# A change to a kernel

A Trainium2 kernel in Tile for eight cores. Each change is traced through the code before it is run; then its result is given, and at the end why.

## The inputs

From the reference program:

~~~python
D_MODEL = 1024
BATCH = 1
SEQ = 512
DEPTH = 1
CHUNK = 64
CONV_CH = D_MODEL
CONV_K = 31
D_INNER = 2 * D_MODEL
HEAD_DIM = 64
N_HEADS = D_INNER // HEAD_DIM
N_GROUPS = 8
HEADS_PER_GROUP = N_HEADS // N_GROUPS
D_STATE = 128
SSM_CONV_K = 4
XBC_CH = D_INNER + 2 * N_GROUPS * D_STATE
FFN_HIDDEN = ((8 * D_MODEL // 3 + 255) // 256) * 256
RMS_EPS = 1e-6
LN_EPS = 1e-5
OFF_Z = 2 * CONV_CH
OFF_XBC = OFF_Z + D_INNER
OFF_DT = OFF_XBC + XBC_CH
OFF_GATE = OFF_DT + N_HEADS
IN_COLS = OFF_GATE + 2 * D_MODEL
kernel_name = "hybrid_conformer_ssd_block"
_drawn_inputs = setup_float32
def setup_float32(seed: int = 0) -> dict:
    key = jax.random.key(0)
    ks = jax.random.split(key, 24)
    f32 = jnp.float32
    def nrm(k, shape, scale):
        return jax.random.normal(k, shape, f32) * scale
    def gain(k, n):
        return 1.0 + 0.05 * jax.random.normal(k, (DEPTH, n), f32)
    u = jax.random.uniform(ks[13], (DEPTH, N_HEADS), f32)
    dt0 = jnp.exp(u * (math.log(0.1) - math.log(1e-3)) + math.log(1e-3))
    dt_bias = dt0 + jnp.log(-jnp.expm1(-dt0))
    a_log = jnp.log(jax.random.uniform(ks[14], (DEPTH, N_HEADS), f32, 1.0, 16.0))
    return {
        "x": nrm(ks[0], (BATCH, SEQ, D_MODEL), 1.0),
        "mix_pre_g": gain(ks[1], D_MODEL),
        "w_in": nrm(ks[2], (DEPTH, D_MODEL, IN_COLS), D_MODEL ** -0.5),
        "gate_b": nrm(ks[3], (DEPTH, 2 * D_MODEL), 0.02),
        "glu_b": nrm(ks[4], (DEPTH, 2 * CONV_CH), 0.02),
        "conv_dw_w": nrm(ks[5], (DEPTH, CONV_K, CONV_CH), CONV_K ** -0.5),
        "conv_dw_b": nrm(ks[6], (DEPTH, CONV_CH), 0.02),
        "conv_ln_g": gain(ks[7], CONV_CH),
        "conv_ln_b": nrm(ks[8], (DEPTH, CONV_CH), 0.02),
        "conv_pw_w": nrm(ks[9], (DEPTH, CONV_CH, D_MODEL), CONV_CH ** -0.5),
        "conv_pw_b": nrm(ks[10], (DEPTH, D_MODEL), 0.02),
        "ssm_conv_w": nrm(ks[11], (DEPTH, SSM_CONV_K, XBC_CH), SSM_CONV_K ** -0.5),
        "ssm_conv_b": nrm(ks[12], (DEPTH, XBC_CH), 0.02),
        "dt_bias": dt_bias,
        "a_log": a_log,
        "d_skip": 1.0 + 0.1 * jax.random.normal(ks[15], (DEPTH, N_HEADS), f32),
        "ssm_norm_g": gain(ks[16], D_INNER),
        "ssm_out_w": nrm(ks[17], (DEPTH, D_INNER, D_MODEL), D_INNER ** -0.5),
        "w_out": nrm(ks[18], (DEPTH, D_MODEL, D_MODEL), D_MODEL ** -0.5),
        "mix_post_g": gain(ks[19], D_MODEL),
        "ffn_pre_g": gain(ks[20], D_MODEL),
        "w_gate_up": nrm(ks[21], (DEPTH, D_MODEL, 2 * FFN_HIDDEN), D_MODEL ** -0.5),
        "w_down": nrm(ks[22], (DEPTH, FFN_HIDDEN, D_MODEL), FFN_HIDDEN ** -0.5),
        "ffn_post_g": gain(ks[23], D_MODEL),
    }
def setup_float32(seed=0):
    import zlib
    import numpy as np
    out = dict(_drawn_inputs(seed))
    spreads = {}
    factors = {'gate_b': 8.0,
     'glu_b': 5.604,
     'conv_dw_b': 3.211,
     'conv_ln_b': 6.83,
     'conv_pw_b': 4.181,
     'ssm_conv_b': 2.961}
    for name, (base, spread) in spreads.items():
        noise = np.random.default_rng([zlib.crc32(name.encode()), seed]).standard_normal(out[name].shape)
        drawn = base * np.exp(spread * noise) if base else spread * noise
        out[name] = jnp.asarray(drawn.astype(out[name].dtype))
    for name, factor in factors.items():
        out[name] = (out[name] * factor).astype(out[name].dtype)
    return out
def setup_inputs():
    return {k: jnp.asarray(v).astype(jnp.bfloat16) for k, v in setup_float32(0).items()}
~~~

## The kernel

This version passes the check below.

~~~python
import math
from concourse import mybir, bass
BF = mybir.dt.bfloat16
F32 = mybir.dt.float32
AF = mybir.ActivationFunctionType
ALU = mybir.AluOpType
CORES = ("core_a", "core_b", "hbm")
G = [list(range(8))]
D = 1024
HID = 352
OFF_Z, OFF_XBC, OFF_DT, OFF_GATE = 2048, 4096, 8192, 8224
def input_shard_spec():
    return {
        "x": (None, CORES, None),
        "conv_dw_w": (None, None, CORES),
        "conv_dw_b": (None, CORES),
        "dt_bias": (None, CORES),
        "a_log": (None, CORES),
        "d_skip": (None, CORES),
        "ssm_norm_g": (None, CORES),
        "w_down": (None, CORES, None),
    }
def kernel(tc, ins, outs):
    nc = tc.nc
    pe, dve, act, pool, sp = nc.tensor, nc.vector, nc.scalar, nc.gpsimd, nc.sync
    pid = sp.partition_id()
    out = outs[0]
    w_in = ins["w_in"][0]
    def kpn(ap):
        return ap.rearrange("(k p) n -> p k n", p=128)
    ET = mybir.EngineType
    SYNC = mybir.DependencyInfo(mybir.DependencyClass.Sync, mybir.DependencyReason.DATA)
    def after(load, trig):
        tc.add_manual_dep(load.ins, trig.ins.name, SYNC, reason="send first")
    with (
        tc.sbuf_pool(name="sb", bufs=1) as sb,
        tc.psum_pool(name="ps", bufs=1) as ps,
        tc.manual_schedule(engines={ET.PE, ET.Activation, ET.Pool, ET.SP, ET.DVE}),
    ):
        def acc(shape=(128, 512), dt=F32, name="acc"):
            return ps.tile(list(shape), dt, name=name, tag="acc", bufs=2)
        def cv(shape=(128, 512), dt=F32, name="cv"):
            return ps.tile(list(shape), dt, name=name, tag="cv", bufs=4)
        def ms(shape=(128, 512), dt=F32, name="ms"):
            return ps.tile(list(shape), dt, name=name, tag="ms", bufs=2)
        def T(shape, dt, name, tag=None):
            return sb.tile(list(shape), dt, name=name, tag=tag or name)
        act.preload_act_table_set("natural_log_exp_and_others")
        xs = T([64, D], BF, "xs")
        act.dma_start(out=xs[:], in_=ins["x"][0])
        vec = T([48, 128], BF, "vec")
        VEC = ["mix_pre_g", "conv_ln_g", "conv_ln_b", "mix_post_g", "ffn_pre_g", "ffn_post_g"]
        act.dma_start(out=vec[0:8, :], in_=ins["mix_pre_g"][0].rearrange("(k p) -> k p", p=128))
        wa = sb.tile([128, 8, 1024], BF, name="wa", tag="wa")
        wx = wa[:, :, 0:512]
        wz = wa[:, :, 512:768]
        wglu = wa[:, :, 768:1024].rearrange("p k (q c) -> p k q c", q=2)
        wdt = T([128, 8, 32], BF, "wdt")
        sp.dma_start(out=wz, in_=kpn(w_in[:, bass.ds(pid * 256 + OFF_Z, 256)]))
        ident = T([128, 128], BF, "ident")
        tri = T([128, 128], BF, "tri")
        trg = T([128, 128], BF, "trg")
        ones = T([128, 512], BF, "ones")
        omean = T([128, 128], BF, "omean")
        epsr = T([128, 1], F32, "epsr")
        epsl = T([128, 1], F32, "epsl")
        dve.memset(ones[:], 1.0)
        dve.memset(wdt[:], 0.0)
        sp.dma_start(out=wdt[:, :, 0:4], in_=kpn(w_in[:, bass.ds(pid * 4 + OFF_DT, 4)]))
        wn4 = T([4, 512], BF, "wn4")
        cw = ins["ssm_conv_w"][0]
        def two(v):
            return v.rearrange("(r n) -> r n", r=2)[:, bass.ds(pid * 128, 128)]
        sp.dma_start(out=wn4[:, 0:256], in_=cw[:, bass.ds(pid * 256, 256)])
        sp.dma_start(out=wn4[:, 256:512].rearrange("j (r n) -> j r n", r=2),
                     in_=cw[:, 2048:4096].rearrange("j (r n) -> j r n", r=2)[:, :, bass.ds(pid * 128, 128)])
        pv = T([10, 128], BF, "pv")
        cb = ins["ssm_conv_b"][0]
        sp.dma_start(out=pv[0:2, :], in_=cb[bass.ds(pid * 256, 256)].rearrange("(a p) -> a p", p=128))
        sp.dma_start(out=wx[:, :, 0:256], in_=kpn(w_in[:, bass.ds(pid * 256 + OFF_XBC, 256)]))
        pool.memset(epsr[:], 1e-6)
        pool.affine_select(out=ident[:], in_=ones[:, 0:128], pattern=[[-1, 128]], compare_op=ALU.is_equal,
                           fill=0.0, base=0, channel_multiplier=1)
        hrow = T([1, 3, 4], BF, "hrow")
        for i, n in enumerate(["a_log", "d_skip"]):
            pool.dma_start(out=hrow[:, 1 + i, :], in_=ins[n][:, :])
        dtb = T([128, 1], BF, "dtb")
        dve.memset(dtb[:], 0.0)
        pool.dma_start(out=dtb[0:4, :], in_=ins["dt_bias"].rearrange("a h -> h a"))
        pool.affine_select(out=tri[:], in_=ones[:, 0:128], pattern=[[1, 128]], compare_op=ALU.is_ge,
                           fill=0.0, base=0, channel_multiplier=-1)
        pool.affine_select(out=trg[:], in_=ones[:, 0:128], pattern=[[-1, 128]], compare_op=ALU.is_gt,
                           fill=0.0, base=0, channel_multiplier=1)
        dve.memset(omean[:], 1.0 / D)
        dve.memset(epsl[:], 1e-5)
        xb = T([128, 4, 515], BF, "xb")
        vp = T([128, 542], BF, "vp")
        dve.memset(xb[:, :, 0:3], 0.0)
        dve.memset(vp[:, 0:30], 0.0)
        d32 = T([128, 32], BF, "d32")
        for r in range(4):
            s = slice(32 * r, 32 * r + 32)
            dve.tensor_copy(d32[s, :], ident[s, s])
        sel = T([128, 4], F32, "sel")
        dve.tensor_copy(sel[:], d32[:, 0:4])
        dtbf = T([128, 1], F32, "dtbf")
        zrow = T([1, 128], BF, "zrow")
        dve.memset(zrow[:], 0.0)
        def warm(n):
            w = ms(name="warm")
            for _ in range(n):
                pe.matmul(w[:], lhsT=ones[:, 0:128], rhs=ones[:], start=True, stop=True)
        warm(7)
        junk = T([64, D], BF, "junk")
        ssq = T([64, 2], F32, "ssq")
        act.activation(junk[:, 0:512], xs[:, 0:512], AF.Square, accum_out=ssq[:, 0:1])
        dve.scalar_tensor_tensor(junk[:, 512:D], xs[:, 512:D], 1.0, xs[:, 512:D], ALU.mult, ALU.mult, accum_out=ssq[:, 1:2])
        ssb = T([64, 1], F32, "ssb")
        dve.tensor_scalar(ssb[:], ssq[:, 1:2], 1.0 / D, 1e-6, ALU.mult, ALU.add)
        lnx = T([64, 1], F32, "lnx")
        rsx = T([64, 1], F32, "rsx")
        act.activation(lnx[:], ssq[:, 0:1], AF.Ln, scale=1.0 / D, bias=ssb[:])
        act.activation(rsx[:], lnx[:], AF.Exp, scale=-0.5)
        dgx = T([64, 64], BF, "dgx")
        vecp = ms([128, 64], BF, "vecp")
        g0 = T([128, 8], F32, "g0")
        pe.transpose(vecp[:, 0:8], vec[0:8, :], ident[0:8, 0:8])
        dve.tensor_copy(g0[:], vecp[:, 0:8])
        dve.tensor_scalar(dgx[:], ident[0:64, 0:64], rsx[:], None, ALU.mult)
        hp = [ms([128, 4, 64], F32, "hp") for _ in range(2)]
        hm = [T([128, 4, 64], BF, f"hm{q}") for q in range(2)]
        hg = [sb.tile([128, 8, 4, 64], BF, name=f"hg{q}", tag=f"hg{q}") for q in range(2)]
        with tc.collective(replica_groups=G, shared_outs=[hg[0][:], hg[1][:]], sems=2) as c:
            for q in range(2):
                for k in range(4):
                    kk = 4 * q + k
                    pe.matmul(hp[q][:, k, :], lhsT=xs[:, 128 * kk:128 * kk + 128], rhs=dgx[:], start=True, stop=True)
                trig = dve.tensor_tensor(hm[q][:], hp[q][:],
                                  g0[:, 4 * q:4 * q + 4].unsqueeze(2).to_broadcast([128, 4, 64]), ALU.mult)
                inc = c.remote_dma_broadcast_einops(hg[q][:], hm[q][:], remote_sem=c.sems[q], repeat="R p k t -> S p R k t")
            for q in range(2):
                c.wait_inc(c.sems[q], inc, acquire=[hg[q][:]])
        warm(4)
        def h(k):
            return hg[k // 4][:, :, k % 4, :]
        ld = []
        for q in range(2):
            ld.append(sp.dma_start(out=wx[:, :, 256 + 128 * q:384 + 128 * q],
                                   in_=kpn(w_in[:, bass.ds(pid * 128 + OFF_XBC + 2048 + 1024 * q, 128)])))
        for l in ld:
            after(l, trig)
        sp.dma_start(out=pv[2:4, :], in_=two(cb[2048:4096]))
        sp.dma_start(out=pv[6:8, :], in_=two(ins["glu_b"][0]))
        sp.dma_start(out=pv[8:10, :], in_=two(ins["gate_b"][0]))
        pool.dma_start(out=pv[4:6, :], in_=ins["ssm_norm_g"][0].rearrange("(a p) -> a p", p=128))
        st31 = T([32, 128], BF, "st31")
        pool.dma_start(out=st31[0:31, :], in_=ins["conv_dw_w"][0])
        pool.dma_start(out=st31[31:32, :], in_=ins["conv_dw_b"][:, :])
        for i, n in enumerate(VEC):
            if i:
                pool.dma_start(out=vec[8 * i:8 * i + 8, :], in_=ins[n][0].rearrange("(k p) -> k p", p=128))
        pwb = T([128, D], BF, "pwb")
        pool.memset(pwb[:], 0.0)
        pool.dma_start(out=pwb[0:1, :], in_=ins["conv_pw_b"][:, :])
        for q in (1, 0):
            sp.dma_start(out=wglu[:, :, q, :], in_=kpn(w_in[:, bass.ds(pid * 128 + 1024 * q, 128)]))
        wg = T([128, 8, 2, 128], BF, "wg")
        for q in range(2):
            sp.dma_start(out=wg[:, :, q, :], in_=kpn(w_in[:, bass.ds(pid * 128 + OFF_GATE + 1024 * q, 128)]))
        wpw = sb.tile([128, 8, D], BF, name="wpw", tag="wpw")
        wso = sb.tile([128, 16, D], BF, name="wso", tag="wso")
        for q in range(2):
            sp.dma_start(out=wpw[:, 4 * q:4 * q + 4, :], in_=kpn(ins["conv_pw_w"][0, 512 * q:512 * q + 512, :]))
        for q in range(4):
            sp.dma_start(out=wso[:, 4 * q:4 * q + 4, :], in_=kpn(ins["ssm_out_w"][0, 512 * q:512 * q + 512, :]))
        hr_ps = ms([128, 512], F32, "hr_ps")
        dtp = hr_ps[:, 0:16].rearrange("p (c h) -> p c h", c=4)
        alp = hr_ps[:, 16:24].rearrange("p (c h) -> p c h", c=2)
        for i in range(2):
            pe.matmul(alp[:, i, :], lhsT=ones[0:1, 0:128], rhs=hrow[:, 1 + i, :], start=True, stop=True)
        dve.tensor_copy(dtbf[:], dtb[:])
        eal = T([128, 4], F32, "eal")
        act.activation(eal[:], alp[:, 0, :], AF.Exp)
        dsk = T([128, 4], F32, "dsk")
        dve.tensor_copy(dsk[:], alp[:, 1, :])
        dgd = [T([128, 128], BF, f"dgd{r}") for r in range(2)]
        for r in range(2):
            for q in range(2):
                s = slice(64 * q, 64 * q + 64)
                dve.tensor_scalar(dgd[r][s, :], ident[s, :], dsk[s, 2 * r + q:2 * r + q + 1], None, ALU.mult)
        zr = [T([128, 512], BF, f"zr{r}") for r in range(2)]
        za = [cv(name="za") for r in range(2)]
        for q in range(2):
            for r in range(2):
                for k in range(4 * q, 4 * q + 4):
                    pe.matmul(za[r][:], lhsT=wz[:, k, 128 * r:128 * r + 128], rhs=h(k), start=(k == 0), stop=(k == 7))
        dtps = cv(name="dtps")
        for k in range(8):
            o = 32 * (k % 4)
            pe.matmul(dtps[o:o + 32, :], lhsT=wdt[:, k, :], rhs=h(k), start=(k < 4), stop=(k >= 4), tile_position=(0, o))
        dtq = T([128, 512], F32, "dtq")
        act.activation(dtq[:], dtps[:], AF.Identity, bias=dtbf[:])
        for r in range(2):
            act.copy(zr[r][:], za[r][:])
        dta = T([128, 4, 4], F32, "dta")
        dt = T([128, 4, 4], F32, "dt")
        dA = T([128, 4, 4], BF, "dA")
        R = sb.tile([128, 4, 4, 128], BF, name="R", tag="R")
        dec = T([128, 2, 4, 4], F32, "dec")
        decp = hr_ps[:, 32:64].rearrange("p (a c h) -> p a c h", a=2, c=4)
        LEM = sb.tile([128, 3, 4, 4, 128], BF, name="LEM", tag="LEM")
        L, E, M = LEM[:, 0], LEM[:, 1], LEM[:, 2]
        def steps():
            for c in range(4):
                pe.matmul(dtp[:, c, :], lhsT=dtq[:, 128 * c:128 * c + 128], rhs=sel[:], start=True, stop=True)
            act.activation(dta[:], dtp, AF.Abs)
            act.activation(dta[:], dta[:], AF.Exp, scale=-1.0)
            act.activation(dta[:], dta[:], AF.Ln, bias=1.0)
            dve.scalar_tensor_tensor(dt[:], dtp, 0.0, dta[:], ALU.max, ALU.add)
            dve.scalar_tensor_tensor(dA[:], dt[:], -1.0, eal[:].unsqueeze(1).to_broadcast([128, 4, 4]), ALU.mult, ALU.mult)
            for hh in (0, 3, 1, 2):
                eng = pool if hh == 3 else dve
                eng.tensor_tensor(R[:, hh], tri[:].unsqueeze(1).to_broadcast([128, 4, 128]),
                                  dA[:, :, hh].unsqueeze(2).to_broadcast([128, 4, 128]), ALU.mult)
        def decays(hh):
            sg = cv([128, 512], F32, "sg")
            pe.matmul(sg[:], lhsT=trg[:], rhs=R[:, hh], start=True, stop=True)
            act.activation(L[:, hh], sg[:].rearrange("p (c l) -> p c l", c=4), AF.Exp)
            eg = cv([128, 512], F32, "eg")
            pe.matmul(eg[:], lhsT=ones[:, 0:128], rhs=R[:, hh], start=True, stop=True)
            act.activation(E[:, hh], eg[:].rearrange("p (c l) -> p c l", c=4), AF.Exp)
        wn4c = T([4, 4, 128], BF, "wn4c")
        dw4 = T([128, 16, 32], BF, "dw4")
        pc = T([128, 10], F32, "pc")
        gbh = T([128, 3], F32, "gbh")
        w31 = T([128, 32], F32, "w31")
        dw31 = T([128, 32, 32], BF, "dw31")
        vc = T([128, 6, 8], F32, "vc")
        gbc = T([128, 5, 8, 64], BF, "gbc")
        def params():
            dve.tensor_copy(wn4c[:].rearrange("j c (r i) -> j c r i", r=4),
                            wn4[:].rearrange("j (r c i) -> j c r i", r=4, c=4))
            st4p = cv([128, 128], BF, "st4p")
            for c in range(4):
                pe.transpose(st4p[:, 4 * c:4 * c + 4], wn4c[:, c, :], ident[0:4, 0:4])
            pe.transpose(st4p[:, 16:26], pv[:], ident[0:10, 0:10])
            pe.transpose(st4p[:, 32:64], st31[:], ident[0:32, 0:32])
            pe.transpose(st4p[:, 64:112], vec[:], ident[0:48, 0:48])
            w4 = T([128, 16], F32, "w4")
            dve.tensor_copy(w4[:], st4p[:, 0:16])
            dve.tensor_tensor(dw4[:], d32[:].unsqueeze(1).to_broadcast([128, 16, 32]),
                              w4[:].unsqueeze(2).to_broadcast([128, 16, 32]), ALU.mult)
            dve.tensor_copy(pc[:], st4p[:, 16:26])
            dve.tensor_scalar(gbh[:], pc[:, 7:10], 0.5, None, ALU.mult)
            dve.tensor_scalar(w31[:, 0:31], st4p[:, 32:63], 0.5, None, ALU.mult)
            dve.tensor_copy(w31[:, 31:32], st4p[:, 63:64])
            dve.tensor_copy(vc[:], st4p[:, 64:112].rearrange("p (a k) -> p a k", a=6))
            pool.tensor_tensor(dw31[:], d32[:].unsqueeze(1).to_broadcast([128, 32, 32]),
                               w31[:].unsqueeze(2).to_broadcast([128, 32, 32]), ALU.mult)
            for i in range(5):
                pool.tensor_copy(gbc[:, i], vc[:, 1 + i, :].unsqueeze(2).to_broadcast([128, 8, 64]))
        def proj(w, a=None, ks=range(8)):
            a = acc() if a is None else a
            for k in ks:
                pe.matmul(a[:], lhsT=w(k), rhs=h(k), start=(k == 0), stop=(k == 7))
            return a
        def xbc_proj(c):
            a = acc()
            for k in range(8):
                for r in range(4):
                    pe.matmul(a[32 * r:32 * r + 32, :], lhsT=wx[:, k, 128 * r + 32 * c:128 * r + 32 * c + 32], rhs=h(k),
                              start=(k == 0), stop=(k == 7), tile_position=(0, 32 * r))
            if c % 2:
                dve.tensor_copy(xb[:, c, 3:515], a[:])
            else:
                act.copy(xb[:, c, 3:515], a[:])
        xbc_proj(0)
        steps()
        xbc_proj(1)
        xbc_proj(2)
        pe.matmul(decp[:, 0], lhsT=trg[:], rhs=dA[:], start=True, stop=True)
        pe.matmul(decp[:, 1], lhsT=ones[:, 0:128], rhs=dA[:], start=True, stop=True)
        act.activation(dec[:], decp, AF.Exp)
        params()
        dj = T([128, 6, 4], F32, "dj")
        dve.tensor_copy(dj[:, 0:3], dec[:, 0, 0:3])
        dve.tensor_tensor(dj[:, 3:5], dj[:, 0:2], dec[:, 1, 1:3], ALU.mult)
        dve.tensor_tensor(dj[:, 5], dj[:, 3], dec[:, 1, 2], ALU.mult)
        decays(0)
        decays(1)
        xbc_proj(3)
        decays(2)
        decays(3)
        ag = proj(lambda k: wglu[:, k, 1, :])
        for hh in range(4):
            dve.tensor_tensor(L[:, hh], L[:, hh], tri[:].unsqueeze(1).to_broadcast([128, 4, 128]), ALU.mult)
        cps = [cv(name="c4") for _ in range(4)]
        for j in range(4):
            for c in range(4):
                for r in range(4):
                    pr = slice(32 * r, 32 * r + 32)
                    pe.matmul(cps[r][32 * c:32 * c + 32, :], lhsT=dw4[pr, 4 * c + j, :], rhs=xb[pr, c, j:j + 512],
                              start=(j == 0), stop=(j == 3), tile_position=(32 * r, 32 * c))
        act.preload_act_table_set("silu_and_others")
        tg = T([128, 512], BF, "tg")
        act.activation(tg[:], ag[:], AF.Tanh, scale=0.5, bias=gbh[:, 0:1])
        dve.tensor_scalar(tg[:], tg[:], 1.0, None, ALU.add)
        xbc = [T([128, 512], BF, f"xbc{r}") for r in range(4)]
        for r in (3, 0, 1, 2):
            act.activation(xbc[r][:], cps[r][:], AF.Silu, bias=pc[:, r:r + 1])
        xT, bT, cT = xbc[0:2], xbc[2], xbc[3]
        Cs = sb.tile([128, 4, 4, 128], BF, name="Cs", tag="Cs")
        cT3 = cT[:].rearrange("p (c l) -> p c l", c=4)
        for hh in range(4):
            (pool if hh > 1 else dve).tensor_tensor(Cs[:, hh], E[:, hh], cT3, ALU.mult)
        av = proj(lambda k: wglu[:, k, 0, :])
        xtp = acc([128, 4, 4, 64], BF, "xtp")
        for c in range(4):
            for r in range(2):
                pe.transpose(xtp[:, c, 2 * r:2 * r + 2, :], xT[r][:, 128 * c:128 * c + 128], ident[:])
        cbp = ms(name="cbp")
        for c in range(4):
            s = slice(128 * c, 128 * c + 128)
            pe.matmul(cbp[:, s], lhsT=bT[:, s], rhs=cT[:, s], start=True, stop=True)
        btp = ms([128, 3, 128], BF, "btp")
        for c in range(3):
            pe.transpose(btp[:, c, :], bT[:, 128 * c:128 * c + 128], ident[:])
        cbm = T([128, 4, 128], BF, "cbm")
        act.copy(cbm[:], cbp[:].rearrange("p (c l) -> p c l", c=4))
        btok = T([128, 3, 128], BF, "btok")
        act.copy(btok[:], btp[:])
        dve.scalar_tensor_tensor(vp[:, 30:542], av[:], pc[:, 6:7], tg[:], ALU.add, ALU.mult)
        vS = T([128, 8, 64], BF, "vS")
        gS = T([128, 8, 2, 64], BF, "gS")
        yS = T([128, 8, 2, 64], BF, "yS")
        vR = T([128, 8, 64], BF, "vR")
        gR = T([128, 8, 2, 64], BF, "gR")
        yR = T([128, 8, 2, 64], BF, "yR")
        xdt = T([128, 4, 4, 64], BF, "xdt")
        xde = T([128, 6, 4, 64], BF, "xde")
        dve.tensor_tensor(xdt[:].rearrange("p c h q -> p (c h) q"), xtp[:].rearrange("p c h q -> p (c h) q"),
                          dt[:].rearrange("p c h -> p (c h)").unsqueeze(2).to_broadcast([128, 16, 64]), ALU.mult)
        def decayed(eng, j, n):
            eng.tensor_tensor(xde[:, j:j + n].rearrange("p c h q -> p (c h) q"), xdt[:, 0:n].rearrange("p c h q -> p (c h) q"),
                              dj[:, j:j + n].rearrange("p c h -> p (c h)").unsqueeze(2).to_broadcast([128, 4 * n, 64]), ALU.mult)
        decayed(pool, 3, 2)
        decayed(dve, 0, 3)
        decayed(dve, 5, 1)
        for hh in (0, 1, 2):
            dve.tensor_tensor(M[:, hh], L[:, hh], cbm[:], ALU.mult)
        pool.tensor_tensor(M[:, 3], L[:, 3], cbm[:], ALU.mult)
        sz = T([128, 2, 512], BF, "sz")
        for r in range(2):
            act.activation(sz[:, r], zr[r][:], AF.Silu)
        act.preload_act_table_set("natural_log_exp_and_others")
        vps = [cv(name="c31") for _ in range(4)]
        def taps(m):
            for c in range(4):
                j = 4 * m + c
                for r in range(4):
                    pr = slice(32 * r, 32 * r + 32)
                    rhs = ones[pr, :] if j == 31 else vp[pr, j:j + 512]
                    pe.matmul(vps[r][32 * c:32 * c + 32, :], lhsT=dw31[pr, j, :], rhs=rhs,
                              start=(m == 0), stop=(m == 7), tile_position=(32 * r, 32 * c))
        for m in range(8):
            taps(m)
        S = T([128, 3, 4, 64], BF, "S")
        Tp = [ms([128, 2, 4, 64], F32, "Tp") for _ in range(2)]
        for j, cs in enumerate((((0, 0),), ((0, 3), (1, 1)), ((0, 5), (1, 4), (2, 2)))):
            for n, (c, sl) in enumerate(cs):
                pe.matmul(Tp[j // 2][:, j % 2], lhsT=btok[:, c, :], rhs=xde[:, sl], start=(n == 0), stop=(n == j))
        vpart = T([128, 4, 512], BF, "vpart")
        act.copy(vpart[:, 0, :], vps[0][:])
        act.copy(S[:, 0:2], Tp[0][:])
        act.copy(S[:, 2], Tp[1][:, 0])
        for r in range(1, 4):
            if r < 2:
                act.copy(vpart[:, r, :], vps[r][:])
            else:
                dve.tensor_copy(vpart[:, r, :], vps[r][:])
        yg = [T([128, 2, 256], BF, f"yg{r}") for r in range(2)]
        yn = [T([128, 2, 256], BF, f"yn{r}") for r in range(2)]
        ysq = [T([128, 2, 256], BF, f"ysq{r}") for r in range(2)]
        wo = sb.tile([128, 8, D], BF, name="wo", tag="wa")
        wgu = sb.tile([128, 8, 2, HID], BF, name="wgu", tag="LEM")
        wd = T([128, 3, D], BF, "wd")
        wgup = ins["w_gate_up"][0]
        def bc64(t):
            return t.unsqueeze(1).to_broadcast([128, 8, 64])
        with tc.collective(replica_groups=G, shared_outs=[vR[:], gR[:], yR[:]], sems=3) as col:
            Y = [acc([128, 2, 256], F32, "Y") for _ in range(2)]
            for f in range(2):
                y = Y[f]
                for r in range(2):
                    pe.matmul(y[:, r, :], lhsT=dgd[r][:], rhs=xT[r][:, 256 * f:256 * f + 256], start=(r == 0), stop=True,
                              skip_group_check=True)
                for r in range(2):
                    for c in (2 * f, 2 * f + 1):
                        s = slice(128 * (c % 2), 128 * (c % 2) + 128)
                        for q in range(2):
                            pe.matmul(y[64 * q:64 * q + 64, r, s], lhsT=xdt[:, c, 2 * r + q, :], rhs=M[:, 2 * r + q, c, :],
                                      start=False, stop=True, tile_position=(0, 64 * q), skip_group_check=True)
            for f in range(2):
                y = Y[f]
                for r in range(2):
                    for c in (2 * f, 2 * f + 1):
                        s = slice(128 * (c % 2), 128 * (c % 2) + 128)
                        for q in range(2):
                            if c:
                                pe.matmul(y[64 * q:64 * q + 64, r, s], lhsT=S[:, c - 1, 2 * r + q, :], rhs=Cs[:, 2 * r + q, c, :],
                                          start=False, stop=True, tile_position=(0, 64 * q), skip_group_check=True)
                dve.tensor_tensor(yg[f][:], y[:], sz[:, :, 256 * f:256 * f + 256], ALU.mult)
                dve.tensor_tensor(ysq[f][:], yg[f][:], yg[f][:], ALU.mult)
            vsum = cv(name="vsum")
            for r in range(4):
                pe.matmul(vsum[32 * r:32 * r + 32, :], lhsT=d32[:], rhs=vpart[:, r, :], start=True, stop=True,
                          tile_position=(0, 32 * r))
            act.copy(vS[:], vsum[:].rearrange("p (s t) -> p s t", s=8))
            iv = col.remote_dma_broadcast_einops(vR[:], vS[:], remote_sem=col.sems[0], rearrange="R p S f -> S p R f")
            for f in range(2):
                for r in range(2):
                    dve.tensor_scalar(yn[f][:, r], yg[f][:, r], pc[:, 4 + r:5 + r], None, ALU.mult)
            yms = [cv([128, 256], F32, "yms") for _ in range(2)]
            yln = [T([128, 256], F32, f"yln{f}") for f in range(2)]
            yrs = [T([128, 256], BF, f"yrs{f}") for f in range(2)]
            def yrstd(f):
                for r in range(2):
                    pe.matmul(yms[f][:], lhsT=ones[:, 0:128], rhs=ysq[f][:, r], start=(r == 0), stop=(r == 1))
                act.activation(yln[f][:], yms[f][:], AF.Ln, scale=1.0 / 256, bias=epsr[:])
                act.activation(yrs[f][:], yln[f][:], AF.Exp, scale=-0.5)
            def ysend(f):
                return dve.tensor_tensor(yS[:, 4 * f:4 * f + 4].rearrange("p s r t -> p r s t"),
                                         yn[f][:].rearrange("p r (s t) -> p r s t", s=4),
                                         yrs[f][:].rearrange("p (s t) -> p s t", s=4).unsqueeze(1).to_broadcast([128, 2, 4, 64]), ALU.mult)
            yrstd(0)
            ysend(0)
            gc = proj(lambda k: wg[:, k, 0, :], acc(), range(4))
            yrstd(1)
            col.wait_inc(col.sems[0], iv, acquire=[vR[:]])
            mu = ms([128, 64], F32, "mu")
            for k in range(8):
                pe.matmul(mu[:], lhsT=omean[:], rhs=vR[:, k, :], start=(k == 0), stop=(k == 7))
            xc = T([128, 8, 64], BF, "xc")
            dve.tensor_tensor(xc[:], vR[:], bc64(mu[:]), ALU.subtract)
            ysent = ysend(1)
            iy = col.remote_dma_broadcast_einops(yR[:], yS[:], remote_sem=col.sems[1], rearrange="R p S q f -> S p R q f")
            after(sp.dma_start(out=wo[:, 0:4, :], in_=kpn(ins["w_out"][0, 0:512, :])), ysent)
            xq = T([128, 8, 64], BF, "xq")
            act.activation(xq[:], xc[:], AF.Square)
            proj(lambda k: wg[:, k, 0, :], gc, range(4, 8))
            gs = proj(lambda k: wg[:, k, 1, :], acc(), range(4))
            va = ms([128, 64], F32, "va")
            for k in range(8):
                pe.matmul(va[:], lhsT=omean[:], rhs=xq[:, k, :], start=(k == 0), stop=(k == 7))
            proj(lambda k: wg[:, k, 1, :], gs, range(4, 8))
            vl = T([128, 64], F32, "vl")
            vr = T([128, 64], BF, "vr")
            act.activation(vl[:], va[:], AF.Ln, bias=epsl[:])
            act.activation(vr[:], vl[:], AF.Exp, scale=-0.5)
            act.preload_act_table_set("silu_and_others")
            u1 = T([128, 8, 64], BF, "u1")
            dve.tensor_tensor(u1[:], xc[:], gbc[:, 0], ALU.mult)
            dve.tensor_tensor(u1[:], u1[:], bc64(vr[:]), ALU.mult)
            dve.tensor_tensor(u1[:], u1[:], gbc[:, 1], ALU.add)
            vs = T([128, 8, 64], BF, "vs")
            for q, g in enumerate((gc, gs)):
                gsent = act.activation(gS[:, :, q, :], g[:].rearrange("p (s t) -> p s t", s=8), AF.Tanh, scale=0.5, bias=gbh[:, 1 + q:2 + q])
            act.activation(vs[:], u1[:], AF.Silu)
            col.wait_inc(col.sems[1], iy, acquire=[yR[:]])
            ig = col.remote_dma_broadcast_einops(gR[:], gS[:], remote_sem=col.sems[2], rearrange="R p S q f -> S p R q f")
            after(sp.dma_start(out=wo[:, 4:8, :], in_=kpn(ins["w_out"][0, 512:1024, :])), gsent)
            for q in range(2):
                after(sp.dma_start(out=wgu[:, :, q, :], in_=kpn(wgup[:, bass.ds(pid * HID + 2816 * q, HID)])), gsent)
            sp.dma_start(out=wd[:, 0:2, :], in_=kpn(ins["w_down"][0, 0:256, :]))
            sp.dma_start(out=wd[0:96, 2, :], in_=ins["w_down"][0, 256:352, :])
            act.preload_act_table_set("natural_log_exp_and_others")
            xTp = ms([128, 8, 64], BF, "xTp")
            for k in range(8):
                pe.transpose(xTp[:, k, :], xs[:, 128 * k:128 * k + 128], ident[0:64, 0:64])
            xTs = T([128, 8, 64], BF, "xTs")
            act.copy(xTs[:], xTp[:])
            wop = [cv([128, 4, 64], F32, "wop") for _ in range(2)]
            for t in wop:
                pe.matmul(t[:].rearrange("p a b -> p (a b)"), lhsT=zrow[:], rhs=ones[0:1, 0:256], start=True, stop=True)
            mx = T([128, 8, 64], BF, "mx")
            def halves(q):
                sl = slice(4 * q, 4 * q + 4)
                return sl, [(m, slice(128 * m, 128 * m + 128)) for m in range(4 * q, 4 * q + 4)]
            so = []
            for q in range(2):
                so.append(cv([128, 4, 64], F32, "so"))
                for m, s in halves(q)[1]:
                    for k in range(16):
                        pe.matmul(so[q][:, m % 4, :], lhsT=wso[:, k, s], rhs=yR[:, k // 2, k % 2, :], start=(k == 0), stop=(k == 15))
            xsq = T([128, 8, 64], BF, "xsq", "junk")
            act.activation(xsq[:], xTs[:], AF.Square)
            sxx = ms([128, 64], F32, "sxx")
            for k in range(8):
                pe.matmul(sxx[:], lhsT=omean[:], rhs=xsq[:, k], start=(k == 0), stop=(k == 7))
            sxe = T([128, 64], F32, "sxe")
            dve.tensor_scalar(sxe[:], sxx[:], 1e-6, None, ALU.add)
            xg = T([128, 8, 64], BF, "xg", "ysq1")
            pool.tensor_tensor(xg[:], xTs[:], gbc[:, 3], ALU.mult)
            col.wait_inc(col.sems[2], ig, acquire=[gR[:]])
        for q in range(2):
            sl = halves(q)[0]
            dve.scalar_tensor_tensor(mx[:, sl], gR[:, sl, 1, :], 1.0, so[q][:], ALU.add, ALU.mult)
        mc = T([128, 8, 64], BF, "mc")
        for q in range(2):
            sl, ml = halves(q)
            po = acc([128, 4, 64], F32, "po")
            for m, s in ml:
                for k in range(8):
                    pe.matmul(po[:, m % 4, :], lhsT=wpw[:, k, s], rhs=vs[:, k, :], start=(k == 0), stop=False)
                pe.matmul(po[:, m % 4, :], lhsT=pwb[:, s], rhs=ones[:, 0:64], start=False, stop=True)
            dve.scalar_tensor_tensor(mc[:, sl], gR[:, sl, 0, :], 1.0, po[:], ALU.add, ALU.mult)
            dve.tensor_tensor(mx[:, sl], mx[:, sl], mc[:, sl], ALU.add)
        for kh in range(2):
            for m in range(8):
                s = slice(128 * m, 128 * m + 128)
                for k in range(4 * kh, 4 * kh + 4):
                    pe.matmul(wop[m // 4][:, m % 4, :], lhsT=wo[:, k, s], rhs=mx[:, k, :], start=False, stop=(k == 7),
                              skip_group_check=True)
        def rstd(src, n, name):
            sm = ms([128, n], F32, name + "s")
            qs = []
            for j, (p, scale2) in enumerate(src):
                q = T([128, p.shape[1], n], BF, f"{name}q{j}")
                act.activation(q[:], p, AF.Square, scale=scale2)
                qs += [q[:, k, :] for k in range(p.shape[1])]
            for k in range(8):
                pe.matmul(sm[:], lhsT=omean[:], rhs=qs[k], start=(k == 0), stop=(k == 7))
            l = T([128, n], F32, name + "l")
            r = T([128, n], BF, name + "r")
            act.activation(l[:], sm[:], AF.Ln, bias=epsr[:])
            act.activation(r[:], l[:], AF.Exp, scale=-0.5)
            return r
        q1 = [T([128, 4, 64], BF, f"q1{q}") for q in range(2)]
        wv = T([128, 8, 64], BF, "wv", "yg0")
        w2 = T([128, 8, 64], BF, "w2", "yg1")
        xw = T([128, 8, 64], BF, "xw", "yn0")
        wvg = T([128, 8, 64], BF, "wvg", "yn1")
        for q in range(2):
            sl = halves(q)[0]
            act.activation(q1[q][:], wop[q][:], AF.Square, scale=0.5)
            dve.scalar_tensor_tensor(wv[:, sl], wop[q][:], 0.5, gbc[:, 2, sl], ALU.mult, ALU.mult)
            pool.tensor_tensor(wvg[:, sl], wv[:, sl], gbc[:, 3, sl], ALU.mult)
            dve.tensor_tensor(xw[:, sl], wv[:, sl], xTs[:, sl], ALU.mult)
        act.activation(w2[:, 0:4], wv[:, 0:4], AF.Square)
        dve.tensor_tensor(w2[:, 4:8], wv[:, 4:8], wv[:, 4:8], ALU.mult)
        s1 = ms([128, 64], F32, "s1")
        s23 = acc([128, 2, 64], F32, "s23")
        for k in range(8):
            pe.matmul(s1[:], lhsT=omean[:], rhs=q1[k // 4][:, k % 4], start=(k == 0), stop=(k == 7))
        l1 = T([128, 64], F32, "l1")
        r1 = T([128, 64], BF, "r1")
        act.activation(l1[:], s1[:], AF.Ln, bias=epsr[:])
        act.activation(r1[:], l1[:], AF.Exp, scale=-0.5)
        for i, t in enumerate((xw, w2)):
            for k in range(8):
                pe.matmul(s23[:, i], lhsT=omean[:], rhs=t[:, k], start=(k == 0), stop=(k == 7))
        sv = T([128, 64], F32, "sv")
        x1 = T([128, 8, 64], BF, "x1")
        x1g = T([128, 8, 64], BF, "x1g", "ysq0")
        dve.tensor_tensor(x1g[:, 0:4], wvg[:, 0:4], r1[:].unsqueeze(1).to_broadcast([128, 4, 64]), ALU.mult)
        dve.tensor_tensor(sv[:], s23[:, 1], r1[:], ALU.mult)
        dve.tensor_tensor(x1g[:, 4:8], wvg[:, 4:8], r1[:].unsqueeze(1).to_broadcast([128, 4, 64]), ALU.mult)
        dve.scalar_tensor_tensor(sv[:], s23[:, 0], 2.0, sv[:], ALU.mult, ALU.add)
        dve.tensor_tensor(x1g[:, 0:4], x1g[:, 0:4], xg[:, 0:4], ALU.add)
        dve.tensor_tensor(sv[:], sv[:], r1[:], ALU.mult)
        dve.tensor_tensor(x1g[:, 4:8], x1g[:, 4:8], xg[:, 4:8], ALU.add)
        dve.tensor_tensor(sv[:], sv[:], sxe[:], ALU.add)
        l2 = T([128, 64], F32, "l2")
        r2 = T([128, 64], BF, "r2")
        act.activation(l2[:], sv[:], AF.Ln)
        act.activation(r2[:], l2[:], AF.Exp, scale=-0.5)
        warm(11)
        act.preload_act_table_set("silu_and_others")
        h2 = [T([128, n, 32], BF, f"h2{q}") for q, n in enumerate((4, 4, 8))]
        h2a = sb.tile([128, 2, 8, 4, 32], BF, name="h2a", tag="hg0")
        h2g = [h2a[:, 0], h2a[:, 1]]
        h2g.append(sb.tile([128, 8, 8, 32], BF, name="h2g2", tag="hg1"))
        fS2 = [sb.tile([128, 2, 8, 4, 32], BF, name=f"fS{n}", tag=n) for n in ("Cs", "R")]
        fS = [fS2[q // 2][:, q % 2] for q in range(4)]
        fR = [T([128, 8, 4, 32], BF, f"fR{q}") for q in range(4)]
        oS = [T([32, D], BF, f"oS{q}") for q in range(2)]
        oR = [sb.tile([32, 8, D], BF, name=f"oR{q}", tag="wso" if q else "wpw") for q in range(2)]
        fa = [T([128, 3, 256], BF, f"fa{q}") for q in range(2)]
        W = (128, 128, 96)
        with tc.collective(replica_groups=G, shared_outs=[h2a[:], h2g[2][:]] + [t[:] for t in fR + oR], sems=9) as col:
            def hid(q, ch):
                for i in ch:
                    w = W[i]
                    pg = acc([128, 2, 256], F32, "gu")
                    for u in range(2):
                        for k in range(8):
                            pe.matmul(pg[0:w, u, :], lhsT=wgu[:, k, u, 128 * i:128 * i + w], rhs=h2g[2][:, :, k, :] if q else h2g[k // 4][:, :, k % 4, :],
                                      start=(k == 0), stop=(k == 7))
                    fs = sb.tile([128, 256], BF, name="fs", bufs=2)
                    act.activation(fs[0:w, :], pg[0:w, 0, :], AF.Silu)
                    dve.tensor_tensor(fa[q][0:w, i, :], fs[0:w, :], pg[0:w, 1, :], ALU.mult)
            def down(q, p):
                t = 2 * q + p
                for b in range(2):
                    a = cv([128, 2, 256], F32, "dn")
                    for mm in range(2):
                        m = 4 * p + 2 * b + mm
                        for i, w in enumerate(W):
                            pe.matmul(a[:, mm, :], lhsT=wd[0:w, i, 128 * m:128 * m + 128], rhs=fa[q][0:w, i, :], start=(i == 0), stop=(i == 2))
                    o = fS[t][:, :, 2 * b:2 * b + 2, :]
                    a3 = a[:].rearrange("p m (s t) -> p s m t", s=8)
                    if b:
                        act.copy(o, a3)
                    else:
                        dve.tensor_copy(o, a3)
                return col.remote_dma_broadcast_einops(fR[t][:], fS[t][:], remote_sem=col.sems[2 + t], rearrange="R p S q f -> S p R q f")
            fp = [None, None]
            def collect(q, p, inc):
                t = 2 * q + p
                col.wait_inc(col.sems[2 + t], inc, acquire=[fR[t][:]])
                if not p:
                    fp[q] = ms([128, 8, 32], F32, "fp")
                for r in range(8):
                    pe.matmul(fp[q][:, 4 * p:4 * p + 4, :], lhsT=ident[:], rhs=fR[t][:, r], start=(r == 0), stop=(r == 7))
            def norm(q):
                tl = slice(32 * q, 32 * q + 32)
                t3 = T([128, 8, 32], BF, f"t3{q}")
                r3 = rstd([(fp[q][:], 1.0)], 32, f"r3{q}")
                dve.tensor_tensor(t3[:], fp[q][:], gbc[:, 4, :, tl], ALU.mult)
                dve.tensor_tensor(t3[:], t3[:], r3[:].unsqueeze(1).to_broadcast([128, 8, 32]), ALU.mult)
                dve.tensor_tensor(t3[:], t3[:], x1[:, :, tl], ALU.add)
                return t3
            def send(q, t3):
                for b in range(2):
                    op = acc([32, 512], BF, "op")
                    for k in range(4):
                        pe.transpose(op[:, 128 * k:128 * k + 128], t3[:, 4 * b + k, :], ident[:])
                    if b:
                        act.copy(oS[q][:, 512:1024], op[:])
                    else:
                        dve.tensor_copy(oS[q][:, 0:512], op[:])
                return col.remote_dma_broadcast_einops(oR[q][:], oS[q][:], remote_sem=col.sems[6 + q], repeat="R p f -> S p R f")
            ih = []
            for i, (q, ks) in enumerate(((0, slice(0, 4)), (0, slice(4, 8)), (1, slice(0, 8)))):
                tl = slice(32 * q, 32 * q + 32)
                n = ks.stop - ks.start
                dve.tensor_tensor(h2[i][:], x1g[:, ks, tl], r2[:, tl].unsqueeze(1).to_broadcast([128, n, 32]), ALU.mult)
                ih.append(col.remote_dma_broadcast_einops(h2g[i][:], h2[i][:], remote_sem=col.sems[(0, 1, 8)[i]], repeat="R p k t -> S p R k t"))
            dve.tensor_tensor(x1[:], wv[:], bc64(r1[:]), ALU.mult)
            dve.tensor_tensor(x1[:], x1[:], xTs[:], ALU.add)
            col.wait_inc(col.sems[0], ih[0], acquire=[h2g[0][:]])
            col.wait_inc(col.sems[1], ih[1], acquire=[h2g[1][:]])
            hid(0, (0, 1, 2))
            col.wait_inc(col.sems[8], ih[2], acquire=[h2g[2][:]])
            hid(1, (0,))
            i0 = down(0, 0)
            i0 = down(0, 1)
            hid(1, (1, 2))
            act.preload_act_table_set("natural_log_exp_and_others")
            collect(0, 0, i0)
            collect(0, 1, i0)
            i1 = down(1, 0)
            t3 = norm(0)
            i1 = down(1, 1)
            io = send(0, t3)
            collect(1, 0, i1)
            collect(1, 1, i1)
            t3 = norm(1)
            io = send(1, t3)
            o4 = out[0].rearrange("(r q t) d -> q t r d", r=8, q=2)
            for q in range(2):
                col.wait_inc(col.sems[6 + q], io, acquire=[oR[q][:]])
                sp.dma_start(out=o4[q], in_=oR[q][:])
~~~

## The check

Each version is built for the chip and then run in the instruction-level simulator with its race detector on. The run must end, and the outputs must be finite and agree with the reference within bounds. A version can fail by a data race, a semaphore race, a deadlock, NaN or inf, wrong values, a read of memory that it has not written, or a refusal by the build. The simulator fills memory that was never written with NaN and refuses most reads of bytes that still belong to an earlier tile. Tile gives a tile its slot at its first write; tiles of one tag take their slots in the order in which the code first writes them, while other ready work may be reordered; a deadlock over slots is found when the kernel is built. The race detector takes semaphore waits and drains, with what follows from them, as order. Queue order serves between TensorE's matmuls and transposes, except in the row-tile case below; on another engine it does not order a compute instruction's write after an earlier compute instruction's read, whatever the distance. It also counts as data races, when nothing orders them, two engines on one PSUM bank and 32-partition quadrant, reads included; two matmuls from different row tiles of one tiling mode into one bank and quadrant; and two Pool instructions in which different Q7 cores both read or both write the same 16 partitions, the cores being counted from each operand's start partition. A wait on an engine's compute instruction covers its earlier compute instructions. Most reads of SBUF or PSUM bytes last written under another tensor's name are refused, padding included.

## Change 1, to the kernel above

~~~diff
--- before.py
+++ after.py
@@ -1,5 +1,6 @@
 import math
 from concourse import mybir, bass
+from concourse.libnrt import PhysicalAddress, get_dma_mask_from_physical, logical_to_physical_core_id
 BF = mybir.dt.bfloat16
 F32 = mybir.dt.float32
 AF = mybir.ActivationFunctionType
@@ -8,6 +9,13 @@
 G = [list(range(8))]
 D = 1024
 HID = 352
+def route_to_first(arm):
+    rank = arm.logical % 8
+    base = arm.logical - rank
+    dst = logical_to_physical_core_id(base, arm.node_id_4)
+    masks = [get_dma_mask_from_physical(logical_to_physical_core_id(base + r, arm.node_id_4), dst) for r in range(8)]
+    pa = PhysicalAddress.from_phys(dst, node_id=arm.node_id_4)
+    return rank, pa.pnc, pa.rid, masks[rank], sum(bin(m).count("1") for m in masks)
 OFF_Z, OFF_XBC, OFF_DT, OFF_GATE = 2048, 4096, 8192, 8224
 def input_shard_spec():
     return {
@@ -639,7 +647,12 @@
                         act.copy(oS[q][:, 512:1024], op[:])
                     else:
                         dve.tensor_copy(oS[q][:, 0:512], op[:])
-                return col.remote_dma_broadcast_einops(oR[q][:], oS[q][:], remote_sem=col.sems[6 + q], repeat="R p f -> S p R f")
+                for arm in tc.SwitchCoreId([ET.Pool], n=128):
+                    rank, pnc, rid, mask, inc = route_to_first(arm)
+                    col.remote_dma(oR[q][:, rank, :], oS[q][:], remote_sem=col.sems[6 + q], pid=pnc, routing_id=rid,
+                                   dma_engine_mask=mask)
+                    if rank == 0:
+                        col.wait_inc(col.sems[6 + q], inc, acquire=[oR[q][:]])
             ih = []
             for i, (q, ks) in enumerate(((0, slice(0, 4)), (0, slice(4, 8)), (1, slice(0, 8)))):
                 tl = slice(32 * q, 32 * q + 32)
@@ -662,12 +675,11 @@
             i1 = down(1, 0)
             t3 = norm(0)
             i1 = down(1, 1)
-            io = send(0, t3)
+            send(0, t3)
             collect(1, 0, i1)
             collect(1, 1, i1)
             t3 = norm(1)
-            io = send(1, t3)
+            send(1, t3)
             o4 = out[0].rearrange("(r q t) d -> q t r d", r=8, q=2)
             for q in range(2):
-                col.wait_inc(col.sems[6 + q], io, acquire=[oR[q][:]])
                 sp.dma_start(out=o4[q], in_=oR[q][:])
~~~

### Trace

1. The diff, hunk by hunk.
 - Hunk 1 imports three address helpers. It touches no buffer.
 - Hunk 2 adds `route_to_first(arm)`, which returns rank, destination core, routing id, own mask and the sum of bits over eight masks.
 - Hunk 3 is in `send(q, t3)`. The broadcast of `oS[q]` into `oR[q]` on all cores becomes a loop over `tc.SwitchCoreId([ET.Pool], n=128)`. Each arm issues one `col.remote_dma` into `oR[q][:, rank, :]` on `col.sems[6 + q]`, and the rank 0 arm alone also has `col.wait_inc(..., acquire=[oR[q][:]])`.
 - Hunk 4 drops `io = ` twice and removes `col.wait_inc(col.sems[6 + q], io, acquire=[oR[q][:]])` from the final loop. `sp.dma_start(out=o4[q], in_=oR[q][:])` stays.
 - Tags touched: "wpw" (`oR[0]`) and "wso" (`oR[1]`). Semaphores: 6 and 7 of nine. No PSUM bank and no size changes.

2. Routing by hand. For `arm.logical` = 0: rank 0, base 0, `dst` is the physical core of logical 0. For 5: rank 5, base 0, the same `dst`. For 127: rank 7, base 120, `dst` is the core of logical 120. So every group of eight sends to its own first core. Are the masks consistent between sender and waiter? The sender uses `masks[rank]`, with `r` running over the same `base + r`, and the waiter uses the sum over all eight. If each set bit is one engine's increment, the total equals the sum. The code of `remote_dma` is left out; nothing printed contradicts the count, so this place is left there.

3. Shapes. `oR[q]` is [32, 8, 1024], so `oR[q][:, rank, :]` is [32, 1024] for rank 0 to 7. `oS[q]` is [32, 1024]. They match. Rank 0 receives eight disjoint rows, 0 through 7, its own included, because the rank 0 arm also sends before it waits. On rank 0 all eight rows are written, matching the layout of the former `"R p f -> S p R f"`. The value on core 0 is unchanged.

4. Is `oS[q]` complete when the Pool arm sends? `act.copy(oS[q][:, 512:1024], op[:])` and `dve.tensor_copy(oS[q][:, 0:512], op[:])` both come before the switch, and the DMA names `oS[q][:]` as its source, a dependency that Tile tracks. `oS[0]` and `oS[1]` have separate tags and each is written once. Closed.

5. Does the wait that now sits inside `send(0, t3)` close a cycle? Take rank 0 with q = 0. Its engine stream waits for `send(0)` of ranks 1 to 7. Each of those needs `norm(0)`, which needs `collect(0, 0)` and `collect(0, 1)`, which need `down(0, 0)` and `down(0, 1)` from all ranks, rank 0 included. Rank 0 issued these earlier.
 The later `collect(1, 0)` and `collect(1, 1)` on other ranks need rank 0's `down(1, 0)` and `down(1, 1)`. In program order both precede `io = send(0, t3)` (now `send(0, t3)`). So nothing that another rank needs in order to reach its `send(0)` lies behind rank 0's wait.
 With q = 1: `send(1)` on any rank needs `collect(1, ·)`, again already sent by rank 0; rank 0 leaves its first wait once all `send(0)` have landed. No cycle.

6. Could semaphore 6 or 7 be met by the wrong increments? Semaphore 6 + q is used only in `send(q)`, and the collect semaphores are 2 to 5, the h2 ones 0, 1 and 8. On rank 0 each of 6 and 7 has one wait for its full sum. On the other ranks neither is incremented nor waited on. No wait there can be satisfied early, for there is none.

7. The removed waits. Before the change every core waited on `col.sems[6 + q]` and acquired `oR[q][:]` before its output DMA. Now which cores write `oR[q]`, and which read it?
 Writers: every arm targets `pid=pnc`, the first core of the group. So only rank 0's copy of `oR[q]` is ever written. No other line in the kernel writes `oR`: it appears in its allocation, in `shared_outs`, in `send`, and in the output DMA.
 Readers: the last loop, `for q in range(2): sp.dma_start(out=o4[q], in_=oR[q][:])`. It stands outside the `for arm` loop and carries no rank condition. All eight cores execute it.

8. Is the SP read on rank 0 ordered? The rank 0 arm acquires `oR[q][:]` on a wait of the full sum, and the SP DMA comes later in the code and reads the same tile, so a dependency on the Pool switch is natural. How Tile merges an acquire made in some arms of a switch is not printed. On rank 0 the path is sound as far as the code shows.

9. What do the bytes hold on rank 3, as an example, when SP reads `oR[0]`? `oR[0]` has tag "wpw", whose earlier tile `wpw` is [128, 8, 1024] bf16: 8 × 1024 × 2 = 16384 bytes per partition. `oR[0]` is also 8 × 1024 × 2 = 16384 bytes on 32 partitions. The slot has one buffer, so they coincide. `wpw` was filled by two loads covering k 0 to 3 and 4 to 7, so every byte that `oR[0]` covers was last written under the name `wpw`.
 For `oR[1]`, tag "wso": `wso` is 16 × 1024 × 2 = 32768 bytes and `oR[1]` takes 16384 of it. The `wso` loads fill all sixteen k, so these bytes too were last written as `wso`.

10. Might something on ranks 1 to 7 count as a write of `oR`? The listing in `shared_outs` declares the buffers and moves no bytes. The `acquire` is in the arm guarded by `if rank == 0`, which ranks 1 to 7 do not run; and even an acquire would be a claim, not data. At build time the slot may well be taken through `shared_outs` or the traced arms, so the build need not object. At run time, though, the seven cores' SP queues read `wpw` and `wso` bytes through `oR`.

11. Would this be harmless if only core 0's output were compared? The comparison is not the first obstacle: the simulator runs each core's instructions and refuses most reads of bytes last written under another tensor's name. The refusal falls on the read itself, whatever happens to the output. Were the read let through, ranks 1 to 7 would store rows of conv and SSM weights as their `out`, which would be wrong values wherever those outputs are compared.

12. Could a race come first on those ranks? Their SP read has no remote write to race with, since none arrives. The weight loads into `wpw` and `wso` are consumed by matmuls long before. On rank 0 the remote writes land in the old slots of `wpw` and `wso` after the collective opens, at the same place as before. Nothing here precedes the refusal.

13. Weighing. The routing arithmetic, shapes and order of waits hold as far as printed, and no deadlock or shared semaphore is found. What is certain on every schedule is that seven of eight cores run the unguarded output DMA on an `oR` that nobody wrote there and that overlays `wpw` and `wso`. The smaller risks are the builder's handling of the switch arms and the unseen mask accounting. The forecast is a refused read of stale bytes on a core other than the first, with wrong values as the alternative.

Verdict before the run: it reads memory that it has not written, or goes out of bounds (chance of passing: 10 in 100).

### Result

The version read memory that it had not written, or went out of bounds.

~~~text
concourse.bass_interp.WorkerFailure: Worker process crashed during simulation: 2 (exit code 1), 3 (exit code 1), 4 (exit code 1), 5 (exit code 1), 6 (exit code 1), 7 (exit code 1), 8 (exit code 1)
Worker 2 raised RuntimeError: Attempt to read data for sbuf tensor oR0_1332 (id: 136) accessed memory that's potentially conflicting with
- wpw_228 (line 178, id: 41)
(The other workers' errors are in this exception's `raised`, and on stderr.)
~~~

## Trying a fix

Steps 7 and 9 found this fault. `oR0_1332` read over `wpw_228` on worker 2 is `oR[0]` in slot "wpw"; workers 2 to 8 are ranks 1 to 7. This repair confines the output DMA to rank 0; its existing arm already holds the wait.

~~~diff
--- before.py
+++ after.py
@@ -654,4 +654,5 @@
                     if rank == 0:
                         col.wait_inc(col.sems[6 + q], inc, acquire=[oR[q][:]])
+                        pool.dma_start(out=out[0].rearrange("(r q t) d -> q t r d", r=8, q=2)[q], in_=oR[q][:])
             ih = []
             for i, (q, ks) in enumerate(((0, slice(0, 4)), (0, slice(4, 8)), (1, slice(0, 8)))):
@@ -681,5 +682,2 @@
             t3 = norm(1)
             send(1, t3)
-            o4 = out[0].rearrange("(r q t) d -> q t r d", r=8, q=2)
-            for q in range(2):
-                sp.dma_start(out=o4[q], in_=oR[q][:])
~~~

Only rank 0 now reads `oR[q]`, in the arm that announces the count, so the read waits for all eight rows and ranks 1 to 7 read nothing stale. Pool on rank 0 may hold on `send(0)`, which needs only sends that it issued before, so no cycle forms. The main risk is that the check compares `out` on all eight cores; the next is how the switch treats a plain DMA in one kind of arm. Chance of passing: 66 in 100.

The patched version passed the check.

The run confirms that the switch arm can hold the plain DMA and that the check passes with `out` stored only by rank 0; the patched version was not run on a chip. The patch cures the fault. It gives up the issue of the output DMA from SP: on rank 0 it now sits in Pool's queue, so the read for q = 0 can hold `send(1, t3)` until all eight rows have landed.

## Why change 1 failed

The rule that decides the case is the check's own: most reads of SBUF or PSUM bytes last written under another tensor's name are refused, and the output DMA's read of `oR[q]` is one of them. Before the change `repeat="R p f -> S p R f"` filled `oR[q]` on every core, and each core's output DMA waited for that data. A wait alone would not have protected the other seven cores, because `wait_inc` supplies no bytes.

On a chip the seven cores would store weight bytes as their `out`, by the code. The failing run did not settle whether those outputs matter; the patched version passes with them unwritten by this DMA.

The trace in hindsight. The forecast was right, and by the real cause: steps 7 and 9 decided it.

Step 5 is false in "Its engine stream waits for `send(0)` of ranks 1 to 7" and in "rank 0 leaves its first wait once all `send(0)` have landed": by default `wait_inc` holds no engine; later accesses of `oR[q]` wait. Its finding of no cycle stands. In the patched version Pool can hold there, at the output DMA, and the run still ended.

Step 6 is false in "On the other ranks neither is incremented nor waited on" and in "for there is none". A dependent after the join waits for the largest count, with the other arms padded up to it, so in the failing version their SP read did have a wait, on a padded count.

Steps 2, 8 and 10 rested on left-out lines. The patched version keeps the masks and the sum, which settles step 2 for the simulator. It reads `oR[q]` inside the arm, so it does not test step 8's read after the join. Step 11's wrong-values alternative was not run.

To carry over. When a broadcast to all cores becomes a send to one core, check every later read of the receive buffer: each must run only on a core where its bytes have been written, since a wait cannot supply bytes that nobody sent.
